# A change to a kernel

A Trainium2 kernel in raw Bass. Each change is traced through the code before it is run; then its result is given, and at the end why.

## The inputs

From the reference program:

~~~python
D_MODEL = 1024
BATCH = 1
SEQ = 256
DEPTH = 2
HEAD_DIM = 64
N_MOBA_HEADS = D_MODEL // (2 * HEAD_DIM)
N_DSA_HEADS = D_MODEL // (2 * HEAD_DIM)
MOBA_WIDTH = N_MOBA_HEADS * HEAD_DIM
DSA_WIDTH = N_DSA_HEADS * HEAD_DIM
MIX_WIDTH = MOBA_WIDTH + DSA_WIDTH
ROPE_THETA = 500000.0
ROPE_DIM = HEAD_DIM // 4
MOBA_BLOCK = 256
MOBA_TOPK = 3
MOBA_Q_CHUNK = 32
N_IDX_HEADS = 8
IDX_DIM = 64
DSA_TOPK = 256
DSA_Q_CHUNK = 64
D_FF = 2816
CONV_WIDTH = 3
NORM_EPS = 1e-6
N_MOD = 6
PROJ_WIDTH = 3 * MOBA_WIDTH + 3 * DSA_WIDTH + N_IDX_HEADS * IDX_DIM + IDX_DIM + N_IDX_HEADS
GRID_W = 64
CTX_LEN = 256
EPS = 1e-6
ROPE_BASE = 10000.0
MLA_HEADS = 8
MLA_Q_RANK = D_MODEL // 4
MLA_KV_RANK = D_MODEL // 8
MLA_NOPE = 64
MLA_ROPE = 32
MLA_V = 64
MLA_IN = MLA_Q_RANK + MLA_KV_RANK + MLA_ROPE
MLA_SCALE = (MLA_NOPE + MLA_ROPE) ** -0.5
Q_BLOCK = 128
CONV_DIM = D_MODEL // 2
EVEN_IN = MLA_IN + 3 * CONV_DIM
EVEN_MIX = MLA_HEADS * MLA_V + CONV_DIM
ML_HEADS = 4
ML_CHUNK = 64
def setup_inputs(seed=0):
    out = dict(first_inputs(seed))
    for name, value in second_inputs(seed + 1).items():
        if name != "x":
            out[name + "_2"] = value
    return out
def setup_inputs(seed=0):
    import zlib
    import numpy as np
    out = dict(_drawn_inputs(seed))
    spreads = {}
    factors = {'g_post_mix': 3.967,
     'g_pre_ffn': 3.388,
     'b_conv': 4.233,
     'g_post_ffn': 4.332,
     'norm1_g_2': 4.593,
     'norm2_g_2': 46.176,
     'mla_q_norm_2': 32.005,
     'mla_kv_norm_2': 32.403,
     'mla_w_uq_2': 2.746,
     'mlstm_head_g_2': 64.0,
     'norm_f_g_2': 8.534}
    for name, (base, spread) in spreads.items():
        noise = np.random.default_rng([zlib.crc32(name.encode()), seed]).standard_normal(out[name].shape)
        drawn = base * np.exp(spread * noise) if base else spread * noise
        out[name] = __import__('jax').numpy.asarray(drawn.astype(out[name].dtype))
    for name, factor in factors.items():
        out[name] = (out[name] * factor).astype(out[name].dtype)
    return out
~~~

## The kernel

This version passes the check below. Parts that the changes do not touch are left out, as marked.

~~~python
from contextlib import ExitStack
import concourse.bass as bass
from concourse import mybir
F32 = mybir.dt.float32
F32R = mybir.dt.float32r
U32 = mybir.dt.uint32
ALU = mybir.AluOpType
ACT = mybir.ActivationFunctionType
AX = mybir.AxisListType.X
NEG = -1.0e30
GONE = -3.0e38
EPS = 1e-6
NSLOT = 9
CONSTS = {}
_at = 0
for _n, _w in (("id", 128), ("cm", 512), ("cmb", 512), ("one", 128), ("up", 128), ("lo", 128),
               ("cs1", 16), ("sn1", 16), ("cs2", 32), ("sn2", 32), ("io", 16)):
    CONSTS[_n] = (_at, _w)
    _at += _w
NCONST = _at
SLAB = NCONST + 4096 + 27648 + 8192 + 6144 + 4096 + 512 + 32 + 512 + 188
class Engine:
    def __init__(self, eng, sem, chain):
        self.eng, self.sem, self.chain = eng, sem, chain
        self.n = 0
        self.seen = {}
        self.open = False
    def wait(self, *deps):
        for d in deps:
            if d is None:
                continue
            if isinstance(d, list):
                self.wait(*d)
                continue
            key, sem, val = d
            if val > self.seen.get(key, 0):
                self.eng.wait_ge(sem, val)
                self.seen[key] = val
    def last(self):
        assert not self.open
        return (self.sem.name, self.sem, self.n)
    def __call__(self, f, *deps, sig=True, chain=None):
        self.wait(*deps)
        if (self.chain if chain is None else chain) and self.n:
            self.wait(self.last())
        ins = f(self.eng)
        self.open = not sig
        if sig:
            ins.then_inc(self.sem, 1)
            self.n += 1
            return self.last()
class Joined:
    def __init__(self, *parts):
        self.parts = parts
    def __getitem__(self, k):
        return next(p[k] for p in self.parts if k in p)
def program(nc, D, out):
    with ExitStack() as ctx:
        def sb(name, cols, dt=F32):
            return ctx.enter_context(nc.sbuf_tensor(name, [128, cols], dt))
        def sem(name):
            return ctx.enter_context(nc.semaphore(name))
        ctx.enter_context(nc.sbuf_tensor("slab", [128, SLAB], F32))
        base = [nc.sbuf_base - 4 * SLAB]
        def at(name, cols, dt=F32, where=None):
            a = base[0] if where is None else where
            if where is None:
                base[0] += 4 * cols
            return nc.alloc_sbuf_tensor_at(name, [128, cols], dt, offset=a), a
        C, _ = at("C", NCONST)
        X, _ = at("X", 4096)
        AR, ar_at = at("AR", 27648)
        HTt, ht_at = at("HT", 8192)
        MODt, _ = at("MOD", 6144)
        T, _ = at("T", 4096)
        SM, _ = at("SM", 512)
        CC, _ = at("CC", 32)
        BR, _ = at("BR", 512)
        WC, _ = at("WC", 188)
        HLR, _ = at("HLR", 12288, F32R, ar_at + 4 * 4096)
        HTR, _ = at("HTR", 8192, F32R, ht_at)
        GTR, _ = at("GTR", 11264, F32R, ar_at + 4 * 16384)
        PSt = ctx.enter_context(nc.psum_tensor("PS", [128, 4096], F32))
        PE = Engine(nc.tensor, sem("s_pe"), False)
        V = Engine(nc.vector, sem("s_v"), True)
        A = Engine(nc.scalar, sem("s_a"), True)
        G = Engine(nc.gpsimd, sem("s_g"), False)
        S = Engine(nc.sync, sem("s_s"), False)
        def cst(n):
            a, w = CONSTS[n]
            return C[:, a:a + w]
        ident = cst("id")
        def view(buf, a, *dims):
            n = 1
            for d in dims:
                n *= d
            v = buf[:, a:a + n]
            if len(dims) == 2:
                return v.rearrange("p (a b) -> p a b", b=dims[1])
            if len(dims) == 3:
                return v.rearrange("p (a b c) -> p a b c", b=dims[1], c=dims[2])
            return v
        Xt = view(X, 0, 4, 1024)
        HH_, HL_ = view(HTR, 0, 8, 512), view(HTR, 4096, 8, 512)
        MOD = view(MODt, 0, 6, 1024)
        BIG = 16384
        dsems = {}
        def dma(eng, name, dst, src, *deps):
            if name not in dsems:
                dsems[name] = [sem("d_" + name), 0]
            s = dsems[name]
            eng.wait(*deps)
            if s[1]:
                eng.wait(("d_" + name, s[0], s[1]))
            eng.eng.dma_start(dst, src).then_inc(s[0], 16)
            s[1] += 16
            return ("d_" + name, s[0], s[1])
        def fence(*engs):
            toks = [e.last() for e in (PE, V, A, G) if e.n]
            for e in engs:
                e.wait(*toks)
        bank_free = [[] for _ in range(8)]
        turn = [0]
        def bank():
            while bank_free[turn[0] % 8] is None:
                turn[0] += 1
            i = turn[0] % 8
            turn[0] += 1
            deps = bank_free[i]
            bank_free[i] = None
            return i, PSt[:, i * 512:(i + 1) * 512], deps
        def release(i, tok):
            bank_free[i] = [tok]
        RAWS = {0: AR[:, 0:2048], 1: AR[:, 2048:4096], 2: X[:, 2048:4096], 3: AR[:, 12288:14336],
                4: AR[:, 14336:16384]}
        raws = []
        ring_free = {}
        loads = [0]
        def load(src, nk, nw):
            i = raws[loads[0] % len(raws)]
            loads[0] += 1
            dst = view(RAWS[i], 0, nk, nw)
            deps = ring_free[i]
            assert deps is not None
            ring_free[i] = None
            tok = dma(S, f"w{i}", dst, src, deps)
            return i, dst, tok
        def unload(i, tok):
            ring_free[i] = [tok]
        hl_free = {}
        hls = []
        splits = [0]
        def set_rings(raw, hl, *deps):
            toks = [t for r in (ring_free, hl_free) for t in r.values()] + list(deps)
            raws[:], hls[:] = raw, hl
            loads[0] = splits[0] = 0
            ring_free.clear()
            hl_free.clear()
            for i in raw:
                ring_free[i] = toks
            for j in hl:
                hl_free[j] = toks
        def load_split(src, nk, nw):
            i, raw, tw = load(src, nk, nw)
            j = hls[splits[0] % len(hls)]
# ... lines 166 to 176 left out
        ready = []
        def ahead():
            while plan and len(ready) < len(hls) and hl_free[hls[splits[0] % len(hls)]] is not None:
                ready.append(load_split(*plan.pop(0)))
        def take_w(nk, nw):
            ahead()
            j, hi, lo, tw = ready.pop(0)
            assert tuple(hi.shape) == (128, nk, nw), (hi.shape, nk, nw)
            return j, hi, lo, tw
        def done_w(j, tok):
            hl_free[j] = [tok]
        def lin_reqs(w, nk, cols):
            wv = w.rearrange("(c p) n -> p c n", p=128)
            kk = min(nk, 4)
            return [(wv[:, k0:k0 + kk, c0:min(c0 + 512, cols[1])], kk, min(512, cols[1] - c0))
                    for c0 in range(cols[0], cols[1], 512) for k0 in range(0, nk, kk)]
        def up_reqs(l):
            ws = [D[n][l].rearrange("(c p) n -> p c n", p=128) for n in ("w_up_act", "w_up_lin")]
            return [(w[:, :, c0:c0 + 256], 8, 256) for c0 in range(0, 2816, 256) for w in ws]
        def down_reqs(l):
            wd = D["w_down"][l].rearrange("(c p) n -> p c n", p=128)
            return [(wd[:, c0:c0 + 2, :], 2, 1024) for c0 in range(0, 22, 2)]
        def conv_reqs():
            wv = D["even_w_in_2"][0].rearrange("(c p) n -> p c n", p=128)
            return [(wv[:, :, 416 + 512 * i + 128 * j:672 + 512 * i + 128 * j], 8, 256)
                    for j in (0, 2) for i in (1, 2, 0)]
        def key_reqs(l):
            wq = D["peer_w_q_2"][l].rearrange("(c p) n -> p c n", p=128)
            return [(wq[:, :, u * 128:u * 128 + 256], 8, 256) for u in range(0, 16, 2)]
        def mm3(bk, lh, ll, rh, rl, start, stop, sig):
            PE(lambda e: e.matmul(bk, lh, rh, start=start, stop=False), sig=False)
            PE(lambda e: e.matmul(bk, lh, rl, start=False, stop=False), sig=False)
            return PE(lambda e: e.matmul(bk, ll, rh, start=False, stop=stop), sig=sig)
        bg = []
        def fill(n=1):
            for _ in range(n):
                if bg:
                    bg.pop(0)()
        smn = [0]
        def sm(n):
            if smn[0] + n > 512:
                smn[0] = 0
            a = smn[0]
            smn[0] += n
            return SM[:, a:a + n]
        ev = [0]
        def evac(dst, src, *deps):
            ev[0] += 1
            if ev[0] % 2:
                return A(lambda e: e.activation(dst, src, ACT.Copy), *deps)
            return V(lambda e: e.tensor_copy(dst, src), *deps)
# ... lines 228 to 239 left out
        def mods(w, row0, jobs, A0):
# ... lines 241 to 243 left out
            used = []
            def first_half(j, outs, hh, kh):
                if hh == 0 and kh == 0:
                    for ci, dst, kind, gain in outs:
# ... lines 248 to 267 left out
                if kh == 1:
                    pieces[0] += 1
                    hold.append(used[:])
                    used.clear()
            def second_half(keep=0):
                if len(hold) <= keep:
                    return
# ... lines 275 to 302 left out
            return steps, last
        dum = CC[:, 24:25]
        V(lambda e: e.memset(dum, 1.0))
        A.wait(V.last())
        mod_free = [None] * 6
        def rstd(srcs, width, junk, *deps):
            n = len(srcs)
            ss, ms, sq, rs = sm(n), sm(n), sm(n), sm(n)
            A(lambda e: e.activation(dum, dum, ACT.Sqrt))
            A.wait(*deps)
            for i, s in enumerate(srcs):
                A(lambda e: e.activation(junk(i), s, ACT.Square, accum_out=ss[:, i:i + 1]), chain=(i == 0))
            V(lambda e: e.tensor_scalar(ms, ss, 1.0 / width, EPS, ALU.mult, ALU.add), A.last())
            A(lambda e: e.activation(sq, ms, ACT.Sqrt), V.last())
            V(lambda e: e.reciprocal(rs, sq), A.last())
            return rs
        def modnorm(H, tiles, modrow, mt):
            rs = rstd([Xt[:, t, :] for t in tiles], 1024, lambda i: H[:, tiles[i], :], V.last())
            toks = {}
            for i, t in enumerate(tiles):
                sh, sc = modrow(t)
                V(lambda e: e.scalar_tensor_tensor(out=H[:, t, :], in0=Xt[:, t, :], scalar=rs[:, i:i + 1],
                                                   in1=MOD[:, sc, :], op0=ALU.mult, op1=ALU.mult),
                  A.last(), mt[sc])
                toks[t] = (V if i % 2 else G)(
                    lambda e: e.tensor_tensor(H[:, t, :], H[:, t, :], MOD[:, sh, :], ALU.add), mt[sh], V.last())
            for i, t in enumerate(tiles):
                sh, sc = modrow(t)
                mod_free[sh] = mod_free[sc] = [toks[x] for x in tiles]
            return toks
        def turn4(dst, src, nchunk, *deps):
            toks = []
            for c0 in range(0, nchunk, 4):
                n = min(4, nchunk - c0)
                bi, bk, bd = bank()
                PE.wait(bd, *deps)
                for i in range(n):
                    tp = PE(lambda e: e.transpose(bk[:, i * 128:(i + 1) * 128],
                                                  src[:, (c0 + i) * 128:(c0 + i + 1) * 128], ident),
                            sig=(i == n - 1))
                tv = evac(dst(c0, n), bk[:, 0:n * 128].rearrange("p (a b) -> p a b", b=128), tp)
                release(bi, tv)
                toks.append(tv)
            return toks
        def turn4s(c_at, t, src, nchunk, *deps):
            toks = []
            for c0 in range(0, nchunk, 4):
                n = min(4, nchunk - c0)
                bi, bk, bd = bank()
                PE.wait(bd, *deps)
                for i in range(n):
                    tp = PE(lambda e: e.transpose(bk[:, i * 128:(i + 1) * 128],
                                                  src[:, (c0 + i) * 128:(c0 + i + 1) * 128], ident),
                            sig=(i == n - 1))
                b3 = bk[:, 0:n * 128].rearrange("p (a b) -> p a b", b=128)
                hi = HH_[:, c_at + c0:c_at + c0 + n, t * 128:(t + 1) * 128]
                lo = HL_[:, c_at + c0:c_at + c0 + n, t * 128:(t + 1) * 128]
                th = A(lambda e: e.activation(hi, b3, ACT.Copy), tp)
                tl = V(lambda e: e.tensor_tensor(lo, b3, hi.bitcast(F32), ALU.subtract), th)
                release(bi, tl)
                toks.append(tl)
            return toks
        def halves(kc, t):
            return HH_[:, kc, t * 128:(t + 1) * 128], HL_[:, kc, t * 128:(t + 1) * 128]
        def linear(w, nk, cols, tiles, lhs, take, *deps):
            wv = w.rearrange("(c p) n -> p c n", p=128)
            kk = min(nk, 4)
            PE.wait(*deps)
            for c0 in range(cols[0], cols[1], 512):
                n = min(512, cols[1] - c0)
                bs = [bank() for _ in tiles]
                outs = []
                for k0 in range(0, nk, kk):
                    j, hi, lo, tw = take_w(kk, n)
                    ahead()
                    PE.wait(tw)
                    for (bi, bk, bd), t in zip(bs, tiles):
                        PE.wait(bd)
                        for kc in range(kk):
                            lh, ll = lhs(k0 + kc, t)
                            tp = mm3(bk[:, 0:n], lh, ll, hi[:, kc, :], lo[:, kc, :], k0 + kc == 0,
                                     k0 + kc == nk - 1, kc == kk - 1)
                        if k0 + kk == nk:
                            outs.append((t, bi, bk, tp))
                    done_w(j, tp)
                    ahead()
                    if k0 + kk < nk:
                        fill()
                for t, bi, bk, tp in outs:
                    release(bi, take(t, c0, n, bk[:, 0:n], tp))
                fill()
        def pipeline(n, *stages):
            keep = {}
            for i in range(n + len(stages) - 1):
                for k, st in enumerate(stages):
                    if 0 <= i - k < n:
                        keep[i - k] = st(i - k) if k == 0 else st(i - k, keep[i - k])
        ACB = [AR[:, BIG + 10240 + 512 * i:BIG + 10752 + 512 * i] for i in range(2)]
        def mix_jobs(l):
            return [(1, [(0, 1, "scale", D["g_pre_mix"][l])]), (0, [(0, 0, "shift", None)]),
                    (2, [(0, 2, "gate", D["g_post_mix"][l])])]
        def start_bg(sm_):
            assert not bg
            bg.extend(sm_[0])
            return sm_[1]
        def flush():
            fill(len(bg))
        def first(l, mt):
# ... lines 411 to 414 left out
            H = view(T, 0, 2, 1024)
            th = modnorm(H, [0, 1], lambda t: (0, 1), mt)
            toks = []
            for t in range(2):
                toks += turn4s(0, t, H[:, t, :], 8, th[t])
            PR = view(AR, BIG, 2, 3656)
            linear(D["w_in"][l], 8, (0, 3656), [0, 1], halves,
                   lambda t, c0, n, bk, tp: evac(PR[:, t, c0:c0 + n], bk, tp), toks)
            flush()
            fence(PE, V, A)
            RT = view(T, 2048, 4, 256)
# ... lines 426 to 436 left out
            QT = view(HTt, 0, 4, 256)
            KT = view(HTt, 1024, 4, 256)
            QT2 = view(HTt, 2048, 4, 256)
            KT2 = view(HTt, 3072, 4, 256)
            QI = view(AR, BIG + 7312, 4, 256)
            KI = view(AR, BIG + 8336, 1, 256)
            KK = view(AR, BIG + 8592, 2, 128)
            SCO = view(AR, BIG + 8848, 2, 256)
            MSK = view(AR, BIG + 9360, 2, 256)
# ... lines 446 to 458 left out
            R = view(T, 2048, 8, 256)
# ... lines 460 to 463 left out
            for t in range(2):
# ... lines 465 to 491 left out
                V(lambda e: e.tensor_tensor(sc, sc, cst("cm")[:, t * 256:t * 256 + kw], ALU.add))
                def top64(t=t, sc=sc, kw=kw):
                    for r in range(8):
                        m8 = sm(8)
                        V(lambda e: e.max(m8, sc))
                        V(lambda e: e.match_replace(sc, m8, sc, GONE))
                        yield
                    mk = MSK[:, t, 0:kw]
                    V(lambda e: e.tensor_scalar(mk, sc, -1.0e38, NEG, ALU.is_gt, ALU.mult))
                    V(lambda e: e.tensor_tensor(mk, mk, cst("cm")[:, t * 256:t * 256 + kw], ALU.add))
                idx_steps.append(top64())
            SB = [view(HTt, 4096 + i * 1024, 4, 256) for i in range(2)]
            PT = [view(HTt, 6144 + i * 1024, 8, 128) for i in range(2)]
            O = view(T, 0, 2, 1024)
# ... lines 506 to 545 left out
            def s2(u, kept):
# ... lines 547 to 551 left out
                for kt in range(t + 1):
                    bi, bk, bd = bank()
                    PE.wait(bd, ta)
                    for i in range(4):
                        tp = PE(lambda e: e.transpose(bk[:, i * 128:(i + 1) * 128],
# ... lines 557 to 589 left out
            for t in range(2):
                for k in range(2):
                    o = O[:, t, k * 512:k * 512 + 512]
                    gg = T[:, 2048 + k * 512:2560 + k * 512]
                    V(lambda e: e.scalar_tensor_tensor(out=o, in0=o, scalar=rs[:, 2 * t + k:2 * t + k + 1], in1=gg,
                                                       op0=ALU.mult, op1=ALU.mult), tg)
                toks += turn4s(0, t, O[:, t, :], 8, V.last())
            Y = view(T, 0, 2, 1024)
            fence(A, V)
            linear(D["w_out"][l], 8, (0, 1024), [0, 1], halves,
                   lambda t, c0, n, bk, tp: evac(Y[:, t, c0:c0 + n], bk, tp), toks)
            def add_y(gate, mt):
                jk = view(T, 2048, 2, 1024)
                rs = rstd([Y[:, t, :] for t in range(2)], 1024, lambda i: jk[:, i, :], V.last(), PE.last())
                for t in range(2):
                    V(lambda e: e.scalar_tensor_tensor(out=Y[:, t, :], in0=Y[:, t, :], scalar=rs[:, t:t + 1],
                                                       in1=MOD[:, gate, :], op0=ALU.mult, op1=ALU.mult), mt[gate])
                    V(lambda e: e.tensor_tensor(Xt[:, t, :], Xt[:, t, :], Y[:, t, :], ALU.add))
                mod_free[gate] = V.last()
            add_y(2, mt2 if l == 0 else mt)
            fence(PE, V, A)
            th = modnorm(H, [0, 1], lambda t: (3, 4), mt2)
            AF = [T[:, 512 * i:512 * i + 512] for i in range(2)]
# ... lines 613 to 618 left out
            WC_ = view(WC, 88 * l, 4, 22)
            toks = []
            for t in range(2):
                toks += turn4s(0, t, H[:, t, :], 8, th[t])
            GTH, GTL = view(GTR, 0, 22, 256), view(GTR, 5632, 22, 256)
            UP = view(T, 2048, 4, 256)
            CV = view(T, 3072, 4, 256)
# ... lines 626 to 628 left out
            cvf = [None] * 4
            PE.wait(toks)
            for c0 in range(0, 2816, 256):
                b4 = []
                for _ in range(2):
                    j, wh, wlo, tw = take_w(8, 256)
                    PE.wait(tw)
                    if _:
# ... lines 637 to 668 left out
                fill()
            flush()
            fence(PE, A, V)
            bs = [bank() for _ in range(4)]
            PE.wait([b[2] for b in bs])
            for c0 in range(0, 22, 2):
                j, wh, wlo, tw = take_w(2, 1024)
                PE.wait(tw)
                for c in range(2):
                    for t in range(2):
                        ts = slice(t * 128, (t + 1) * 128)
                        for hh in range(2):
                            hs = slice(hh * 512, (hh + 1) * 512)
                            tp = mm3(bs[2 * t + hh][1], GTH[:, c0 + c, ts], GTL[:, c0 + c, ts], wh[:, c, hs],
                                     wlo[:, c, hs], c0 + c == 0, c0 + c == 21, c == 1 and t == 1 and hh == 1)
                done_w(j, tp)
                ahead()
            for t in range(2):
                for hh in range(2):
                    b = bs[2 * t + hh]
                    release(b[0], evac(Y[:, t, hh * 512:(hh + 1) * 512], b[1], tp))
            add_y(5, mt2)
            fence(PE, V, A, G)
            return mt_next
        def softmax_unit(bk, tp, n, scale, P, free):
            mx, nm, su = sm(1), sm(1), sm(1)
            V(lambda e: e.tensor_reduce(mx, bk[:, 0:n], AX, ALU.max), tp)
            V(lambda e: e.tensor_scalar(nm, mx, -scale, None, ALU.mult))
            ta = A(lambda e: e.activation(P[:, 0:n], bk[:, 0:n], ACT.Exp, bias=nm, scale=scale, accum_out=su),
                   V.last(), free)
            return su, ta
        def even(mt):
            t_ctx = dma(G, "ctx", Xt[:, 2:4, :], D["ctx_2"].rearrange("(t p) d -> p t d", p=128), ring_free[2])
            set_rings([0, 1, 3, 4], [0, 1], ring_free[2])
            plan.extend(lin_reqs(D["even_w_in_2"][0], 8, (0, 416)) + conv_reqs()
                        + lin_reqs(D["mla_w_uq_2"][0], 2, (0, 768)) + lin_reqs(D["mla_w_ukv_2"][0], 1, (0, 1024))
                        + lin_reqs(D["even_w_out_2"][0], 8, (0, 1024)) + key_reqs(0))
            ahead()
            A.wait(t_ctx)
            V.wait(t_ctx)
            H = view(T, 0, 4, 1024)
            th = modnorm(H, [0, 1, 2, 3], lambda t: (0, 1) if t < 2 else (3, 4), mt)
            toks = []
            for t in range(4):
                toks += turn4s(0, t, H[:, t, :], 8, th[t])
# ... lines 714 to 718 left out
            PQ = view(AR, BIG, 4, 416)
            Q = view(AR, BIG + 1664, 4, 768)
            K = view(AR, BIG + 4736, 4, 768)
            VV = view(AR, BIG + 7808, 4, 512)
            W = D["even_w_in_2"][0]
            linear(W, 8, (0, 416), [0, 1, 2, 3], halves,
                   lambda t, c0, n, bk, tp: evac(PQ[:, t, c0:c0 + n], bk, tp), toks)
            fence(V, A)
            CT = view(T, 0, 4, 512)
            Z = [view(T, 2048, 2, 260)[:, i, :] for i in range(2)]
            CW = view(WC, 176, 3, 4)
            UB = T[:, 3072:3584]
# ... lines 731 to 783 left out
            def take_kv(t, c0, n, bk, tp):
                s = bk.rearrange("p (h d) -> p h d", d=128)
                h0 = c0 // 128
                A(lambda e: e.activation(Kh[:, t, h0:h0 + 4, 0:64], s[:, :, 0:64], ACT.Copy), tp)
                return A(lambda e: e.activation(VV[:, t, h0 * 64:h0 * 64 + 256].rearrange("p (h d) -> p h d", d=64),
                                                s[:, :, 64:128], ACT.Copy))
# ... lines 790 to 793 left out
            RT = view(T, 2048, 4, 128)
# ... lines 795 to 811 left out
            P = [HTt[:, 2048 + 512 * i:2560 + 512 * i] for i in range(2)]
            PT = [HTt[:, 3072 + 512 * i:3584 + 512 * i] for i in range(2)]
            O = view(T, 2048, 4, 512)
# ... lines 815 to 841 left out
            def s2(u, kept):
# ... lines 843 to 846 left out
                bi, bk, bd = bank()
                PE.wait(bd, ta)
                for i in range(n):
                    tp = PE(lambda e: e.transpose(bk[:, i * 128:(i + 1) * 128], P[u % 2][:, i * 128:(i + 1) * 128],
# ... lines 851 to 882 left out
        def residual(w, tiles, lhs, gate, mt, *deps):
            def take(t, c0, n, bk, tp):
                tmp = T[:, (take.i % 4) * 512:(take.i % 4) * 512 + 512]
                take.i += 1
                tv = V(lambda e: e.tensor_tensor(tmp, bk, MOD[:, gate(t), c0:c0 + n], ALU.mult), tp, mt[gate(t)])
                V(lambda e: e.tensor_tensor(Xt[:, t, c0:c0 + n], Xt[:, t, c0:c0 + n], tmp, ALU.add))
                return tv
            take.i = 0
            linear(w, 8, (0, 1024), tiles, lhs, take, *deps)
            for t in tiles:
                mod_free[gate(t)] = V.last()
        def peer(l, tiles, mt, modrow, gate, nxt=None):
            nt = len(tiles)
            fence(PE, V, A)
            H = view(T, 0, 4, 1024)
            th = modnorm(H, tiles, modrow, mt)
            toks = []
            for t in tiles:
                toks += turn4s(0, t, H[:, t, :], 8, th[t])
            mtn = start_bg(nxt()) if nxt else mt
            SC = view(AR, BIG + 2048, 4, 2048)
            E0 = AR[:, BIG + 10240:BIG + 11264]
            wq = D["peer_w_q_2"][l].rearrange("(c p) n -> p c n", p=128)
            sk = [None] * 4
            QB = [view(AR, BIG, 2, 512)[:, i, :] for i in range(2)]
            SKB = [view(AR, BIG + 1024, 2, 512)[:, i, :] for i in range(2)]
# ... lines 909 to 945 left out
            GW = [HTt[:, 5120 + 128 * i:5248 + 128 * i] for i in range(2)]
            IDXU = [HTt[:, 5376 + 128 * i:5504 + 128 * i].bitcast(U32) for i in range(2)]
            DT = [HTt[:, 5632 + 128 * i:5760 + 128 * i] for i in range(2)]
            DG = [HTt[:, 5888 + 128 * i:6016 + 128 * i] for i in range(8)]
            dg_free = [None] * 8
            TMP = [HTt[:, 512 * i:512 * i + 512] for i in range(2)]
# ... lines 952 to 954 left out
            def idx_at(u, a, n):
                i, h = units[u]
                return IDXU[i % 2][:, 16 * h + a:16 * h + a + n] if u else E0[:, 208 + a:208 + a + n].bitcast(U32)
            def gw_at(u, a, n):
                i, h = units[u]
                return GW[i % 2][:, 16 * h + a:16 * h + a + n] if u else E0[:, 224 + a:224 + a + n]
            def top16(vals, idx, src):
                return [lambda: V(lambda e: e.max(vals[:, 0:8], src)),
                        lambda: V(lambda e: e.max_index(idx[:, 0:8], vals[:, 0:8], src)),
                        lambda: V(lambda e: e.match_replace(src, vals[:, 0:8], src, GONE)),
                        lambda: V(lambda e: e.max(vals[:, 8:16], src)),
                        lambda: V(lambda e: e.max_index(idx[:, 8:16], vals[:, 8:16], src))]
            def topk(u):
                i, h = units[u]
                W = HTt[:, 4096:5120] if u else E0
                VL = view(W, 0, 2, 16)
                IXU = W[:, 32:64].bitcast(U32).rearrange("p (a b) -> p a b", b=16)
                IXF = view(W, 64, 2, 16)
                TV = W[:, 96:112]
                PXU = W[:, 112:128].bitcast(U32)
                ABU = W[:, 128:160].bitcast(U32)
                ABF = W[:, 160:192]
                EX = W[:, 192:208]
                CD = W[:, 256:512]
                OH = W[:, 512:1024]
# ... lines 980 to 992 left out
                def ex():
                    A(lambda e: e.activation(EX, EX, ACT.Exp, accum_out=su), V.last())
                    V(lambda e: e.tensor_scalar(ABU[:, 0:16], PXU, 4, None, ALU.logical_shift_right))
# ... lines 996 to 1004 left out
                def fin():
                    idx_tok[u] = V(lambda e: e.scalar_tensor_tensor(out=idx_at(u, 0, 16), in0=ABF[:, 0:16],
                                                                    scalar=128.0, in1=ABF[:, 16:32],
                                                                    op0=ALU.mult, op1=ALU.add))
# ... lines 1009 to 1013 left out
            def s3(u, te):
                if u == 1:
                    V.wait(te)
                if u >= 10:
                    assert not bg
                    if u == 10:
                        V.wait(acc_free)
                    for _ in range(7):
                        if ahead_0:
                            ahead_0.pop(0)()
                return te
# ... lines 1025 to 1032 left out
            GR = 2
            prev = None
            todo = []
            for g in range(len(units) * (16 // GR) + 1):
# ... lines 1037 to 1068 left out
                if prev is not None:
# ... lines 1070 to 1084 left out
                    if s0 + GR == 128:
                        t = tiles[i]
                        for hh in range(2):
# ... lines 1088 to 1090 left out
                            release(acc[hh][0], tv)
                            V(lambda e: e.tensor_tensor(Xt[:, t, cs], Xt[:, t, cs], TMP[hh], ALU.add))
                        mod_free[gate(t)] = V.last()
                prev = cur
            fence(PE, V, A, G, S)
            return mtn
        def odd(mt):
            set_rings([0, 1, 3, 4], [0, 1], PE.last(), V.last())
            W = D["odd_w_in_2"][0]
# ... lines 1100 to 1103 left out
            H = view(T, 0, 4, 1024)
            th = modnorm(H, [0, 1, 2, 3], lambda t: (0, 1) if t < 2 else (3, 4), mt)
            toks = []
            for t in range(4):
                toks += turn4s(0, t, H[:, t, :], 8, th[t])
            W = D["odd_w_in_2"][0]
# ... lines 1110 to 1117 left out
            Op = view(AR, BIG + 7232, 2, 1024)
            lhs = halves
            linear(W, 8, (0, 512), [0, 1], lhs, lambda t, c0, n, bk, tp: evac(Qp[:, t, :], bk, tp), toks)
            linear(W, 8, (512, 1024), [0, 1, 2, 3], lhs, lambda t, c0, n, bk, tp: evac(Kp[:, t, :], bk, tp))
            linear(W, 8, (1024, 2048), [0, 1, 2, 3], lhs,
                   lambda t, c0, n, bk, tp: evac(Vp[:, t, c0 - 1024:c0 - 1024 + n], bk, tp))
            linear(W, 8, (2048, 2064), [0, 1, 2, 3], lhs, lambda t, c0, n, bk, tp: evac(Gp[:, t, :], bk, tp))
# ... lines 1125 to 1132 left out
            L = view(T, 0, 4, 16)
            E_ = view(T, 64, 4, 16)
# ... lines 1135 to 1152 left out
            B = view(T, 128, 4, 8)
            U = view(T, 160, 4, 8)
# ... lines 1155 to 1159 left out
            UT = T[0:8, 512:1024]
# ... lines 1161 to 1168 left out
            EB = [HTt[:, 1536 + 512 * i:2048 + 512 * i] for i in range(6)]
            PT = [HTt[:, 4608 + 512 * i:5120 + 512 * i] for i in range(2)]
            HH = view(T, 2048, 2, 1024)
# ... lines 1172 to 1237 left out
            def s2(u, tv):
                h, t = units[u]
                E0 = EB[(u % 3) * 2]
                bi, bk, bd = bank()
                PE.wait(bd, tv)
                for i in range(4):
                    tp = PE(lambda e: e.transpose(bk[:, i * 128:(i + 1) * 128], E0[:, i * 128:(i + 1) * 128], ident),
                            sig=(i == 3))
                e_free[u % 3] = tp
                te = evac(PT[u % 2], bk, tp, pt_free[u % 2])
                release(bi, te)
                return te
            def s3(u, te):
                h, t = units[u]
                bi, bk, bd = bank()
                PE.wait(bd, te)
                for i in range(4):
                    tp = PE(lambda e: e.matmul(bk[:, 0:256], PT[u % 2][:, i * 128:(i + 1) * 128],
                                               Vp[:, i, h * 256:(h + 1) * 256], start=(i == 0), stop=(i == 3)),
                            sig=(i == 3))
                pt_free[u % 2] = tp
                release(bi, evac(HH[:, t, h * 256:(h + 1) * 256], bk[:, 0:256], tp))
# ... lines 1260 to 1279 left out
        mt = start_bg(mods(D["w_ada"][0], 0, mix_jobs(0)[:2], ACB))
        fill(2)
        t_x = dma(S, "x", Xt[:, 0:2, :], D["x"].rearrange("(t p) d -> p t d", p=128))
        for e in (V, A):
            e.wait(t_c, t_x)
        flush()
        CR = T[0:22, 0:1408].rearrange("p (j f) -> p j f", f=128)
# ... lines 1287 to 1293 left out
        bi, bk, bd = bank()
# ... lines 1295 to 1304 left out
        mt = first(0, mt)
        mt = first(1, mt)
        mt = even(mt)
        def peer0_mods():
            g1 = D["norm1_g_2"][1]
            two = mods(D["w_mod_2"][0], 24, [(5, [(1, 2, "gate", None), (2, 5, "gate", None)])], ACB)
            more = mods(D["w_mod_2"][1], 36, [(1, [(1, 1, "scale", g1), (2, 4, "scale", g1)]),
                                              (0, [(1, 0, "shift", None), (2, 3, "shift", None)])], ACB)
            return two[0] + more[0], Joined(two[1], more[1])
        mt = peer(0, [0, 1, 2, 3], mt, lambda t: (0, 1) if t < 2 else (3, 4), lambda t: 2 if t < 2 else 5,
                  peer0_mods)
        mt = odd(mt)
        peer(1, [0, 1], mt, lambda t: (0, 1), lambda t: 5)
        tg = dma(G, "g0", MOD[:, 0, :], D["norm_f_g_2"].partition_broadcast(128), mod_free[0])
        rs = rstd([Xt[:, t, :] for t in range(2)], 1024, lambda i: T[:, i * 1024:(i + 1) * 1024], V.last())
# ... lines 1320 to 1326 left out
def constants():
# ... lines 1328 to 1331 left out
    def put(n, a):
        s, w = CONSTS[n]
        out[:, s:s + w] = np.asarray(a, f).reshape(128, w)
# ... lines 1335 to 1349 left out
    col = np.tile(np.arange(64, dtype=f), 4)
# ... lines 1351 to 1353 left out
    put("io", np.tile(np.arange(16), (128, 1)))
    return out
_INS = ["x", "c", "w_ada", "b_ada", "g_pre_mix", "w_in", "g_moba_out", "g_dsa_out", "w_out", "g_post_mix",
# ... lines 1357 to 1360 left out
def kernel(**inputs):
# ... lines 1362 to 1376 left out
    feed, D = {}, {}
    for n, a in arrays.items():
        a = np.ascontiguousarray(a)
        feed["in_" + n] = a
        D[n] = nc.dram_tensor("in_" + n, a.shape, mybir.dt.from_np(a.dtype), kind="ExternalInput").ap()
    D["uv"] = [D.pop("uv0"), D.pop("uv1")]
    out = nc.dram_tensor("out_0", (1, 256, 1024), F32, kind="ExternalOutput").ap()
# ... lines 1384 to 1387 left out
~~~

## The check

Each version is built for the chip and then run in the instruction-level simulator with its race detector on. The run must end, and the outputs must be finite and agree with the reference within bounds. A version can fail by a data race, a semaphore race, a deadlock, NaN or inf, wrong values, a read of memory that it has not written, or a refusal by the build. The simulator fills memory that was never written with NaN and refuses most reads of bytes that still belong to an earlier tile. The race detector takes semaphore waits and drains, with what follows from them, as order. Queue order serves between TensorE's matmuls and transposes, except in the row-tile case below; on another engine it does not order a compute instruction's write after an earlier compute instruction's read, whatever the distance. It also counts as data races, when nothing orders them, two engines on one PSUM bank and 32-partition quadrant, reads included; two matmuls from different row tiles of one tiling mode into one bank and quadrant; and two Pool instructions in which different Q7 cores both read or both write the same 16 partitions, the cores being counted from each operand's start partition. A wait on an engine's compute instruction covers its earlier compute instructions. Most reads of SBUF or PSUM bytes last written under another tensor's name are refused, padding included.

## Change 1, to the kernel above

~~~diff
--- before.py
+++ after.py
@@ -302,34 +302,49 @@
             steps.append(second_half)
             return steps, last
         dum = CC[:, 24:25]
+        eps = CC[:, 25:26]
         V(lambda e: e.memset(dum, 1.0))
+        V(lambda e: e.memset(eps, EPS))
         A.wait(V.last())
         mod_free = [None] * 6
         def rstd(srcs, width, junk, *deps):
             n = len(srcs)
-            ss, ms, sq, rs = sm(n), sm(n), sm(n), sm(n)
+            ss, sq, rs = sm(n), sm(n), sm(n)
             A(lambda e: e.activation(dum, dum, ACT.Sqrt))
             A.wait(*deps)
             for i, s in enumerate(srcs):
                 A(lambda e: e.activation(junk(i), s, ACT.Square, accum_out=ss[:, i:i + 1]), chain=(i == 0))
-            V(lambda e: e.tensor_scalar(ms, ss, 1.0 / width, EPS, ALU.mult, ALU.add), A.last())
-            A(lambda e: e.activation(sq, ms, ACT.Sqrt), V.last())
+            A(lambda e: e.activation(sq, ss, ACT.Sqrt, scale=1.0 / width, bias=eps))
             V(lambda e: e.reciprocal(rs, sq), A.last())
             return rs
+        xt = {}
         def modnorm(H, tiles, modrow, mt):
-            rs = rstd([Xt[:, t, :] for t in tiles], 1024, lambda i: H[:, tiles[i], :], V.last())
-            toks = {}
-            for i, t in enumerate(tiles):
+            A(lambda e: e.activation(dum, dum, ACT.Sqrt))
+            tq, th, done = {}, {}, {}
+            for t in tiles:
+                ss, sq = sm(1), sm(1)
+                A(lambda e: e.activation(H[:, t, :], Xt[:, t, :], ACT.Square, accum_out=ss), xt[t])
+                tq[t] = (sq, A(lambda e: e.activation(sq, ss, ACT.Sqrt, scale=1.0 / 1024, bias=eps)))
+            def mod(t):
                 sh, sc = modrow(t)
-                V(lambda e: e.scalar_tensor_tensor(out=H[:, t, :], in0=Xt[:, t, :], scalar=rs[:, i:i + 1],
-                                                   in1=MOD[:, sc, :], op0=ALU.mult, op1=ALU.mult),
-                  A.last(), mt[sc])
-                toks[t] = (V if i % 2 else G)(
+                sq, ta = tq[t]
+                rs = sm(1)
+                V(lambda e: e.reciprocal(rs, sq), ta, xt[t])
+                V(lambda e: e.scalar_tensor_tensor(out=H[:, t, :], in0=Xt[:, t, :], scalar=rs,
+                                                   in1=MOD[:, sc, :], op0=ALU.mult, op1=ALU.mult), mt[sc])
+                th[t] = (V if t == tiles[0] else G)(
                     lambda e: e.tensor_tensor(H[:, t, :], H[:, t, :], MOD[:, sh, :], ALU.add), mt[sh], V.last())
-            for i, t in enumerate(tiles):
-                sh, sc = modrow(t)
-                mod_free[sh] = mod_free[sc] = [toks[x] for x in tiles]
-            return toks
+                for r in (sh, sc):
+                    mod_free[r] = [th[x] for x in th]
+            def prep(t):
+                k = tiles.index(t)
+                for x in tiles[k:k + 2]:
+                    if x not in th:
+                        mod(x)
+                if t not in done:
+                    done[t] = turn4s(0, t, H[:, t, :], 8, th[t])
+                return done[t]
+            return prep
         def turn4(dst, src, nchunk, *deps):
             toks = []
             for c0 in range(0, nchunk, 4):
@@ -364,10 +379,14 @@
             return toks
         def halves(kc, t):
             return HH_[:, kc, t * 128:(t + 1) * 128], HL_[:, kc, t * 128:(t + 1) * 128]
-        def linear(w, nk, cols, tiles, lhs, take, *deps):
+        def linear(w, nk, cols, tiles, lhs, take, *deps, prep=None, keep=None):
             wv = w.rearrange("(c p) n -> p c n", p=128)
             kk = min(nk, 4)
             PE.wait(*deps)
+            ptok = {}
+            if prep:
+                ahead()
+                ptok[tiles[0]] = prep(tiles[0])
             for c0 in range(cols[0], cols[1], 512):
                 n = min(512, cols[1] - c0)
                 bs = [bank() for _ in tiles]
@@ -377,7 +396,10 @@
                     ahead()
                     PE.wait(tw)
                     for (bi, bk, bd), t in zip(bs, tiles):
-                        PE.wait(bd)
+                        nx = tiles[tiles.index(t) + 1:][:1]
+                        if prep and nx and nx[0] not in ptok:
+                            ptok[nx[0]] = prep(nx[0])
+                        PE.wait(bd, ptok.get(t))
                         for kc in range(kk):
                             lh, ll = lhs(k0 + kc, t)
                             tp = mm3(bk[:, 0:n], lh, ll, hi[:, kc, :], lo[:, kc, :], k0 + kc == 0,
@@ -389,7 +411,10 @@
                     if k0 + kk < nk:
                         fill()
                 for t, bi, bk, tp in outs:
-                    release(bi, take(t, c0, n, bk[:, 0:n], tp))
+                    if keep:
+                        keep(t, c0 // 512, bi, bk, tp)
+                    else:
+                        release(bi, take(t, c0, n, bk[:, 0:n], tp))
                 fill()
         def pipeline(n, *stages):
             keep = {}
@@ -413,13 +438,10 @@
                                 [(4, [(0, 4, "scale", D["g_pre_ffn"][l])]), (3, [(0, 3, "shift", None)]),
                                  (5, [(0, 5, "gate", D["g_post_ffn"][l])])], ACB))
             H = view(T, 0, 2, 1024)
-            th = modnorm(H, [0, 1], lambda t: (0, 1), mt)
-            toks = []
-            for t in range(2):
-                toks += turn4s(0, t, H[:, t, :], 8, th[t])
+            prep = modnorm(H, [0, 1], lambda t: (0, 1), mt)
             PR = view(AR, BIG, 2, 3656)
             linear(D["w_in"][l], 8, (0, 3656), [0, 1], halves,
-                   lambda t, c0, n, bk, tp: evac(PR[:, t, c0:c0 + n], bk, tp), toks)
+                   lambda t, c0, n, bk, tp: evac(PR[:, t, c0:c0 + n], bk, tp), prep=prep)
             flush()
             fence(PE, V, A)
             RT = view(T, 2048, 4, 256)
@@ -594,21 +616,40 @@
                     V(lambda e: e.scalar_tensor_tensor(out=o, in0=o, scalar=rs[:, 2 * t + k:2 * t + k + 1], in1=gg,
                                                        op0=ALU.mult, op1=ALU.mult), tg)
                 toks += turn4s(0, t, O[:, t, :], 8, V.last())
-            Y = view(T, 0, 2, 1024)
             fence(A, V)
-            linear(D["w_out"][l], 8, (0, 1024), [0, 1], halves,
-                   lambda t, c0, n, bk, tp: evac(Y[:, t, c0:c0 + n], bk, tp), toks)
+            yb, ysq = {}, {}
+            def take_y(t, hh, bi, bk, tp):
+                if t not in ysq:
+                    ysq[t] = (sm(1), sm(1), sm(1), sm(1))
+                jk = T[:, 2048 + 512 * (2 * t + hh):2560 + 512 * (2 * t + hh)]
+                A(lambda e: e.activation(jk, bk, ACT.Square, accum_out=ysq[t][hh]), tp)
+                yb[t, hh] = (bi, bk)
             def add_y(gate, mt):
-                jk = view(T, 2048, 2, 1024)
-                rs = rstd([Y[:, t, :] for t in range(2)], 1024, lambda i: jk[:, i, :], V.last(), PE.last())
+                A(lambda e: e.activation(dum, dum, ACT.Sqrt))
+                tq = {}
                 for t in range(2):
-                    V(lambda e: e.scalar_tensor_tensor(out=Y[:, t, :], in0=Y[:, t, :], scalar=rs[:, t:t + 1],
-                                                       in1=MOD[:, gate, :], op0=ALU.mult, op1=ALU.mult), mt[gate])
-                    V(lambda e: e.tensor_tensor(Xt[:, t, :], Xt[:, t, :], Y[:, t, :], ALU.add))
+                    s0, s1_, b, sq = ysq.pop(t)
+                    A(lambda e: e.activation(b, s0, ACT.Identity, scale=1.0 / 1024, bias=eps))
+                    tq[t] = (sq, A(lambda e: e.activation(sq, s1_, ACT.Sqrt, scale=1.0 / 1024, bias=b)))
+                for t in range(2):
+                    sq, ta = tq[t]
+                    rs = sm(1)
+                    V(lambda e: e.reciprocal(rs, sq), ta)
+                    tx = []
+                    for hh in range(2):
+                        bi, bk = yb.pop((t, hh))
+                        cs = slice(512 * hh, 512 * hh + 512)
+                        y = T[:, 1024 * t + 512 * hh:1024 * t + 512 * hh + 512]
+                        tv = V(lambda e: e.scalar_tensor_tensor(out=y, in0=bk, scalar=rs, in1=MOD[:, gate, cs],
+                                                                op0=ALU.mult, op1=ALU.mult), mt[gate])
+                        release(bi, tv)
+                        tx.append((V if hh else G)(
+                            lambda e: e.tensor_tensor(Xt[:, t, cs], Xt[:, t, cs], y, ALU.add), tv))
+                    xt[t] = tx
                 mod_free[gate] = V.last()
+            linear(D["w_out"][l], 8, (0, 1024), [0, 1], halves, None, toks, keep=take_y)
             add_y(2, mt2 if l == 0 else mt)
-            fence(PE, V, A)
-            th = modnorm(H, [0, 1], lambda t: (3, 4), mt2)
+            prep = modnorm(H, [0, 1], lambda t: (3, 4), mt2)
             AF = [T[:, 512 * i:512 * i + 512] for i in range(2)]
             if l == 0:
                 nxt = mods(D["w_ada"][1], 12, mix_jobs(1), AF)
@@ -617,15 +658,14 @@
                            [(1, [(1, 1, "scale", D["norm1_g_2"][0]), (2, 4, "scale", D["norm1_g_2"][0])]),
                             (0, [(1, 0, "shift", None), (2, 3, "shift", None)])], AF)
             WC_ = view(WC, 88 * l, 4, 22)
-            toks = []
-            for t in range(2):
-                toks += turn4s(0, t, H[:, t, :], 8, th[t])
+            toks = [prep(t) for t in range(2)]
             GTH, GTL = view(GTR, 0, 22, 256), view(GTR, 5632, 22, 256)
             UP = view(T, 2048, 4, 256)
             CV = view(T, 3072, 4, 256)
             fence(V, A)
             mt_next = start_bg(nxt)
             upf = [None] * 4
+            gt = []
             cvf = [None] * 4
             PE.wait(toks)
             for c0 in range(0, 2816, 256):
@@ -633,7 +673,7 @@
                 for _ in range(2):
                     j, wh, wlo, tw = take_w(8, 256)
                     PE.wait(tw)
-                    if _:
+                    if _ and len(bg) > (2816 - c0) // 256:
                         fill()
                     for f in range(2):
                         b_ = bank()
@@ -666,29 +706,28 @@
                     th_ = A(lambda e: e.activation(GTH[:, ft, :], cv, ACT.Copy), tg_)
                     cvf[ft % 4] = G(lambda e: e.tensor_tensor(GTL[:, ft, :], cv, GTH[:, ft, :].bitcast(F32),
                                                               ALU.subtract), th_)
+                    gt.append(cvf[ft % 4])
                 fill()
             flush()
-            fence(PE, A, V)
             bs = [bank() for _ in range(4)]
             PE.wait([b[2] for b in bs])
             for c0 in range(0, 22, 2):
                 j, wh, wlo, tw = take_w(2, 1024)
                 PE.wait(tw)
-                for c in range(2):
-                    for t in range(2):
-                        ts = slice(t * 128, (t + 1) * 128)
+                PE.wait(gt[c0], gt[c0 + 1])
+                for t in range(2):
+                    ts = slice(t * 128, (t + 1) * 128)
+                    for c in range(2):
                         for hh in range(2):
                             hs = slice(hh * 512, (hh + 1) * 512)
                             tp = mm3(bs[2 * t + hh][1], GTH[:, c0 + c, ts], GTL[:, c0 + c, ts], wh[:, c, hs],
-                                     wlo[:, c, hs], c0 + c == 0, c0 + c == 21, c == 1 and t == 1 and hh == 1)
+                                     wlo[:, c, hs], c0 + c == 0, c0 + c == 21, c == 1 and hh == 1)
+                    if c0 == 20:
+                        for hh in range(2):
+                            take_y(t, hh, *bs[2 * t + hh][:2], tp)
                 done_w(j, tp)
                 ahead()
-            for t in range(2):
-                for hh in range(2):
-                    b = bs[2 * t + hh]
-                    release(b[0], evac(Y[:, t, hh * 512:(hh + 1) * 512], b[1], tp))
             add_y(5, mt2)
-            fence(PE, V, A, G)
             return mt_next
         def softmax_unit(bk, tp, n, scale, P, free):
             mx, nm, su = sm(1), sm(1), sm(1)
@@ -698,19 +737,14 @@
                    V.last(), free)
             return su, ta
         def even(mt):
-            t_ctx = dma(G, "ctx", Xt[:, 2:4, :], D["ctx_2"].rearrange("(t p) d -> p t d", p=128), ring_free[2])
+            xt[2] = xt[3] = dma(S, "ctx", Xt[:, 2:4, :], D["ctx_2"].rearrange("(t p) d -> p t d", p=128), ring_free[2])
             set_rings([0, 1, 3, 4], [0, 1], ring_free[2])
             plan.extend(lin_reqs(D["even_w_in_2"][0], 8, (0, 416)) + conv_reqs()
                         + lin_reqs(D["mla_w_uq_2"][0], 2, (0, 768)) + lin_reqs(D["mla_w_ukv_2"][0], 1, (0, 1024))
                         + lin_reqs(D["even_w_out_2"][0], 8, (0, 1024)) + key_reqs(0))
             ahead()
-            A.wait(t_ctx)
-            V.wait(t_ctx)
             H = view(T, 0, 4, 1024)
-            th = modnorm(H, [0, 1, 2, 3], lambda t: (0, 1) if t < 2 else (3, 4), mt)
-            toks = []
-            for t in range(4):
-                toks += turn4s(0, t, H[:, t, :], 8, th[t])
+            prep = modnorm(H, [0, 1, 2, 3], lambda t: (0, 1) if t < 2 else (3, 4), mt)
             g2 = D["norm2_g_2"]
             mtn = start_bg(mods(D["w_mod_2"][0], 24,
                                 [(2, [(1, 2, "gate", None), (2, 5, "gate", None)]),
@@ -722,7 +756,7 @@
             VV = view(AR, BIG + 7808, 4, 512)
             W = D["even_w_in_2"][0]
             linear(W, 8, (0, 416), [0, 1, 2, 3], halves,
-                   lambda t, c0, n, bk, tp: evac(PQ[:, t, c0:c0 + n], bk, tp), toks)
+                   lambda t, c0, n, bk, tp: evac(PQ[:, t, c0:c0 + n], bk, tp), prep=prep)
             fence(V, A)
             CT = view(T, 0, 4, 512)
             Z = [view(T, 2048, 2, 260)[:, i, :] for i in range(2)]
@@ -885,7 +919,7 @@
                 tmp = T[:, (take.i % 4) * 512:(take.i % 4) * 512 + 512]
                 take.i += 1
                 tv = V(lambda e: e.tensor_tensor(tmp, bk, MOD[:, gate(t), c0:c0 + n], ALU.mult), tp, mt[gate(t)])
-                V(lambda e: e.tensor_tensor(Xt[:, t, c0:c0 + n], Xt[:, t, c0:c0 + n], tmp, ALU.add))
+                xt[t] = V(lambda e: e.tensor_tensor(Xt[:, t, c0:c0 + n], Xt[:, t, c0:c0 + n], tmp, ALU.add))
                 return tv
             take.i = 0
             linear(w, 8, (0, 1024), tiles, lhs, take, *deps)
@@ -895,10 +929,8 @@
             nt = len(tiles)
             fence(PE, V, A)
             H = view(T, 0, 4, 1024)
-            th = modnorm(H, tiles, modrow, mt)
-            toks = []
-            for t in tiles:
-                toks += turn4s(0, t, H[:, t, :], 8, th[t])
+            prep = modnorm(H, tiles, modrow, mt)
+            toks = [prep(t) for t in tiles]
             mtn = start_bg(nxt()) if nxt else mt
             SC = view(AR, BIG + 2048, 4, 2048)
             E0 = AR[:, BIG + 10240:BIG + 11264]
@@ -1090,7 +1122,7 @@
                                    tp, mtn[gate(t)])
                             release(acc[hh][0], tv)
                             V(lambda e: e.tensor_tensor(Xt[:, t, cs], Xt[:, t, cs], TMP[hh], ALU.add))
-                        mod_free[gate(t)] = V.last()
+                        xt[t] = mod_free[gate(t)] = V.last()
                 prev = cur
             fence(PE, V, A, G, S)
             return mtn
@@ -1102,10 +1134,7 @@
             plan.extend(lin_reqs(D["odd_w_out_2"][0], 8, (0, 1024)) + key_reqs(1))
             ahead()
             H = view(T, 0, 4, 1024)
-            th = modnorm(H, [0, 1, 2, 3], lambda t: (0, 1) if t < 2 else (3, 4), mt)
-            toks = []
-            for t in range(4):
-                toks += turn4s(0, t, H[:, t, :], 8, th[t])
+            prep = modnorm(H, [0, 1, 2, 3], lambda t: (0, 1) if t < 2 else (3, 4), mt)
             W = D["odd_w_in_2"][0]
             g2 = D["norm2_g_2"]
             mtn = start_bg(mods(D["w_mod_2"][1], 36,
@@ -1117,8 +1146,9 @@
             Gp = view(AR, BIG + 7168, 4, 16)
             Op = view(AR, BIG + 7232, 2, 1024)
             lhs = halves
-            linear(W, 8, (0, 512), [0, 1], lhs, lambda t, c0, n, bk, tp: evac(Qp[:, t, :], bk, tp), toks)
-            linear(W, 8, (512, 1024), [0, 1, 2, 3], lhs, lambda t, c0, n, bk, tp: evac(Kp[:, t, :], bk, tp))
+            linear(W, 8, (0, 512), [0, 1], lhs, lambda t, c0, n, bk, tp: evac(Qp[:, t, :], bk, tp), prep=prep)
+            linear(W, 8, (512, 1024), [0, 1, 2, 3], lhs, lambda t, c0, n, bk, tp: evac(Kp[:, t, :], bk, tp),
+                   prep=prep)
             linear(W, 8, (1024, 2048), [0, 1, 2, 3], lhs,
                    lambda t, c0, n, bk, tp: evac(Vp[:, t, c0 - 1024:c0 - 1024 + n], bk, tp))
             linear(W, 8, (2048, 2064), [0, 1, 2, 3], lhs, lambda t, c0, n, bk, tp: evac(Gp[:, t, :], bk, tp))
@@ -1280,10 +1310,11 @@
         mt = start_bg(mods(D["w_ada"][0], 0, mix_jobs(0)[:2], ACB))
         fill(2)
         t_x = dma(S, "x", Xt[:, 0:2, :], D["x"].rearrange("(t p) d -> p t d", p=128))
+        xt[0] = xt[1] = t_x
         for e in (V, A):
             e.wait(t_c, t_x)
         flush()
-        CR = T[0:22, 0:1408].rearrange("p (j f) -> p j f", f=128)
+        CR = T[0:22, 2048:3456].rearrange("p (j f) -> p j f", f=128)
         twc = []
         for l in range(2):
             for j in range(3):
~~~

### Trace

**Step 1. Hunks in order.**
- `eps = CC[:, 25:26]`, a V memset; `rstd` drops `ms` and does scale and bias inside the Sqrt.
- `modnorm` becomes lazy: A squares wait on `xt[t]`, `mod(t)` on V/G, `prep(t)` transposes through `turn4s`. Touches T, SM, MOD, HTR and banks.
- `linear` gains `prep` and `keep`.
- `first`: lazy prep; `take_y`/`add_y` read PSUM directly and hold four banks; `fence(PE, V, A)` before the second norm, the fence before the down matmuls and the final fence are gone; `gt` tokens gate the down matmuls; t and c loops swap; one `fill()` becomes conditional.
- `even`: ctx DMA moves to S, token in `xt[2]`, `xt[3]`.
- `residual` and `peer` set `xt`; `odd` passes `prep` twice.
- Setup: `xt[0] = xt[1] = t_x`; CR moves to T columns 2048:3456.

**Step 2. eps.** Is it written before A reads it? Both memsets precede `A.wait(V.last())`, and V is chained, so that token covers both. Column 25 is inside the 32 columns of CC. What else uses CC lies partly in left-out lines. In `rstd`, the Sqrt on A takes the default chain, so it waits for the last Square; `ss` is complete. The `[128,1]` bias is a legal ACTIVATE operand.

**Step 3. First modnorm in `first(0)`.** A writes H[:,0,:] = T 0:1024 and H[:,1,:] = T 1024:2048 after `xt[0]`= t_x. CR used to sit at T 0:1408 and could be live; it now sits at 2048:3456, outside H. RT reuses 2048 only after `fence(PE, V, A)`. `mod(0)`: reciprocal waits `ta`, which follows the Square on A, so the V write of H is ordered after A's junk write. For tile 1 the shift add is on G and waits `V.last()`, the multiply. `turn4s` makes PE wait `th[t]`. Closed.

**Step 4. `linear` with prep.** tiles [0,1]: `prep(0)` runs mod(0), mod(1), then the transposes of 0. Two banks are taken for bs. At t=0, nx=[1], so `prep(1)` takes and releases one bank at a time. At t=1 nx is empty; PE waits `ptok[1]`. With four tiles, four banks are held and one is cycled, out of eight. Is PE ever open when prep is called? The previous tile ends with kc == kk-1 signalled, so it is not. HTR writes for tile t+1 touch columns (t+1)*128 onward, while running matmuls read tile t's columns. Hi is written after `tp`, and PE completes in order.

**Step 5. Lazy `mod_free`.** Could background jobs overwrite a MOD row before a late `mod`? In `first` and `even`, all tiles are prepared in the first k0 pass, before the first `fill()`. In `odd` the first linear has tiles [0,1]: mods 0, 1, 2 run; then two fills; mod(3) runs in the second linear, reading rows 3 and 4. Rows 0 and 1 have all their readers recorded by then. The job list of `odd` is left out; `peer(1, ...)` needs rows 0, 1 and 5 only. Nothing printed rewrites rows 3 and 4.

**Step 6. `take_y` and banks.** w_out: c0=0 takes two banks, c0=512 two more; all four are kept, leaving four for fills. A reads each bank after its `tp`. jk is T 2048:4096, last read as gg by V; `fence(A, V)` precedes. In `add_y`, b = s0/1024+eps, then sqrt(s1/1024+b): the full mean square plus eps. V's PSUM read waits `ta`, issued after all four A reads, so A and V never meet on a bank; `release(bi, tv)` covers both. The one PSUM input of `scalar_tensor_tensor` is legal, and G's add reads only y and Xt, both SBUF.

**Step 7. Xt and T across the removed fences.** add_y leaves `xt[t]` = [G token for hh 0, V token for hh 1]. The next Square writes T 1024t:1024t+1024, exactly the y bytes those two read, and waits both. G's Xt write waits `tv`, which follows `ta` and hence A's earlier square of Xt, and V's earlier reads. V waits `xt[t]` before its multiply, so G's half is visible. In the second norm, A's hi write into HTR must follow V's read of the former hi: A has waited on a later V token. Closed.

**Step 8. Down matmuls without the fence.** `gt` gets one G token per ft, 22 in all. c0=0 waits gt[0], gt[1]; c0=10 waits gt[10], gt[11]; c0=20 waits gt[20], gt[21]. G waited `th_` for GTH, so both halves are covered. Signal: c == 1 and hh == 1 gives a real token for each t; at c0=20, t=0, banks 0 and 1 are finished and A reads them while PE writes banks 2 and 3. start is c0+c == 0 per bank, stop at 21; right after the loop swap. jk overwrites UP and CV: A waits tp, PE waited gt[21], G's last read of cv, which itself follows the UP readers in the product chain. The `ft` body is partly left out.

**Step 9. AF = T 0:1024 against y in `add_y(5)`.** Who last reads AF? `mods` halves are partly left out. By `flush()` every step is issued before the down matmuls, so PE reads of AF precede tp in PE order, and V writes y after A after tp. V's own uses are chained.

**Step 10. End fence of `first` removed.** Next, PR covers AR BIG..BIG+7312 and ACB covers BIG+10240..BIG+11264, the last columns of GTL. Can a background write hit GTL while PE reads it? V waited ta, which follows the t=1 `take_y` on the final tp; G waited tv; A waited tp itself. All three know the down matmuls are over. PR's evacuations wait a later PE token too.

**Step 11. ctx DMA.** S waits `ring_free[2]`, the last readers of X 2048:4096, and V and A wait `xt[2]`, `xt[3]` before reading. H tiles 2 and 3 write T 2048:4096, last written by A as jk. No cycle: the DMA depends only on earlier splits.

**Step 12. Others.** `residual` and `peer` set `xt` to V tokens after Xt is written; V had waited G's half in mod. `peer` keeps its leading fence and prepares all tiles before `start_bg`. The conditional `fill()` only delays steps that the later `fill()` calls complete; how a `mods` step pairs load and unload is left out. Nested token lists are handled by the recursive `wait`. SM slots turn over in 512 columns, with the middle fences of `first` between reuses.

**Step 13. Weighing.** No fault follows from the printed lines. The riskiest new access is A's junk write over y after the fence went, closed by `xt[t] = tx` with its G and V tokens; next is ACB over GTL, closed by the chain tp, take_y, ta, tv. What remains uncertain is the left-out body of `mods` and the other users of CC and T in setup. The forecast is a pass.

Verdict before the run: it passes the check (chance of passing: 77 in 100).

### Result

The version passed the check.

## Why change 1 passed

A near version failed with a data race:

~~~text
RaceCondition: Single-core race (core 0)
WRITE(T_54) without proper synchronization with prior op READ(T_54) which is PE instruction #9, but this WRITE is only synchronized with PE instructions through #6.
Prior Instruction I-229 :  PE Matmult wait:S[d_wc22]>=16 out=[dt.float32@PS_set+2048:[[4096, 128], [1, 22]]] in=[dt.float32@C_49_set:[[1648, 22], [1, 22]], dt.float32@T_54_set:[[4096, 22], [1, 128]]] start_tensor_calc=True stop_tensor_calc=True is_transpose=True tile_size=(32, 128) tile_position=(0, 0)  update:S[s_pe]++1
[cut]
~~~

From that version to this one:

~~~diff
--- before.py
+++ after.py
@@ -1315,5 +1315,5 @@
             e.wait(t_c, t_x)
         flush()
-        CR = T[0:22, 0:1408].rearrange("p (j f) -> p j f", f=128)
+        CR = T[0:22, 2048:3456].rearrange("p (j f) -> p j f", f=128)
         twc = []
         for l in range(2):
~~~

The tightest place is the first write into H in `first(0)`. The old `rstd` call waited `V.last()` before its Square. The new `modnorm` makes A wait only `xt[t]`, and `xt[0] = xt[1] = t_x` is a DMA token that says nothing about PE.

H is T 0:2048. With `CR = T[0:22, 0:1408]`, the start-up transposes on PE read those same columns. The near version's message shows this: a PE transpose reads `T_54` over 22 partitions and 128 columns as PE instruction #9, while the write is synchronized only through #6. The writer is cut from the message. It is likely A's Square into `H[:, 0, :]`.

`CR = T[0:22, 2048:3456]` still holds 11 × 128 = 1408 columns, but lies past H's end at 2048, so no order is needed there. The next printed view over those columns, `RT = view(T, 2048, 4, 256)`, comes after `fence(PE, V, A)`.

The deciding rule is the check's: only semaphore waits, drains and what follows from them order a write after another engine's earlier read. The message applies it.

The trace in hindsight. Step 3 decided it: it names CR's old place under H, the token `t_x`, and the new place outside H, and so closes the fault the near run shows, though without tying it to the dropped `V.last()`. Step 13 ranks another access as the riskiest.

Step 6 is false in "jk is T 2048:4096, last read as gg by V": the two gg slices cover only T 2048:3072. The last reader of the rest is not printed; `fence(A, V)` makes A wait for every earlier compute instruction of PE, V, A and G, so the step's conclusion holds.

Steps 5, 8, 9 and 12 lean on left-out lines (`mods` and its job list in `odd`, the `ft` body) or, for the SM turnover, on an estimate. The pass settles those doubts for the simulator's check only; the chip is not run.

To carry over. When a norm's first scratch write stops waiting on a compute engine's latest token and waits only on its input's DMA, check every earlier reader of the scratch columns, start-up transposes on PE included, for a wait or for disjoint columns.
